# A change to a kernel

A Trainium2 kernel in raw Bass. Each change is traced through the code before it is run; then its result is given, and at the end why.

## The inputs

From the reference program:

~~~python
D_MODEL = 1024
BATCH = 1
SEQ = 512
DEPTH = 2
CHUNK = 64
Q_BLOCK = 128
HEAD_DIM = 64
N_HEADS_TOTAL = D_MODEL // HEAD_DIM
N_HEADS_B = N_HEADS_TOTAL // 4
N_HEADS_A = (N_HEADS_TOTAL - N_HEADS_B) // 2
N_HEADS_C = N_HEADS_TOTAL - N_HEADS_A - N_HEADS_B
DIFF_QK_DIM = HEAD_DIM // 2
DIFF_V_DIM = HEAD_DIM
WIDTH_A = N_HEADS_A * HEAD_DIM
WIDTH_B = N_HEADS_B * DIFF_V_DIM
WIDTH_C = N_HEADS_C * HEAD_DIM
B_QK_WIDTH = N_HEADS_B * 2 * DIFF_QK_DIM
D_MIX = WIDTH_A + WIDTH_B + WIDTH_C
IN_COLS = 3 * WIDTH_A + 2 * B_QK_WIDTH + WIDTH_B + 3 * WIDTH_C
LEFT_CHUNKS = 8
BAND = (LEFT_CHUNKS + 1) * CHUNK
REL_CLIP = 128
D_FF = 2816
NORM_EPS = 1e-6
NEG_INF = -1e30
FFN_RESIDUAL_WEIGHT = 0.5
N_META = 16
GROUP_HEAD_DIM = 64
D_MIX_2 = D_MODEL
ATTN_HEADS = 8
ATTN_HEAD_DIM = 64
D_ATTN = ATTN_HEADS * ATTN_HEAD_DIM
D_CONV = D_MIX_2 // 4
D_SC = D_MIX_2 - D_ATTN - D_CONV
CONV_KERNEL = 31
SC_KERNEL = 3
FFN_KERNEL = 3
RMS_EPS = 1e-6
LN_EPS = 1e-5
D_IN = sum(IN_SPLITS)
def setup_inputs(seed=0):
    out = dict(first_inputs(seed))
    for name, value in second_inputs(seed + 1).items():
        if name != "x":
            out[name + "_2"] = value
    return out
def setup_inputs(seed=0):
    import zlib
    import numpy as np
    out = dict(_drawn_inputs(seed))
    spreads = {}
    factors = {'diff_lambda_q1': 2.984,
     'diff_lambda_k1': 7.104,
     'a_dw_b_2': 4.28,
     'a_ln_g_2': 2.871,
     'a_ln_b_2': 8.0}
    for name, (base, spread) in spreads.items():
        noise = np.random.default_rng([zlib.crc32(name.encode()), seed]).standard_normal(out[name].shape)
        drawn = base * np.exp(spread * noise) if base else spread * noise
        out[name] = __import__('jax').numpy.asarray(drawn.astype(out[name].dtype))
    for name, factor in factors.items():
        out[name] = (out[name] * factor).astype(out[name].dtype)
    return out
~~~

## The kernel

This version passes the check below. Parts that the changes do not touch are left out, as marked.

~~~python
import math
from contextlib import ExitStack
import concourse.bass as bass
from concourse import mybir
F32 = mybir.dt.float32
F32R = mybir.dt.float32r
ALU = mybir.AluOpType
ACT = mybir.ActivationFunctionType
AX = mybir.AxisListType
P = 128
D = 1024
KD = D // P
FF = 2816
KF = FF // P
SEQ = 512
META = 16
LEAD = 4
LAYERS = 2
PAIR = 2 * P
# ... lines 20 to 31 left out
KINDS = "AAABBCCC"
# ... lines 33 to 37 left out
UNITS1 = 32
# ... lines 39 to 60 left out
QB = 5
# ... lines 62 to 103 left out
def schedule1():
    n = UNITS1
    steps = [Step() for s in range(n + LAG1 + 1)]
    for s, st in enumerate(steps):
        st.pv = []
# ... lines 109 to 114 left out
        if s > LAG1:
            st.pv = [s - LAG1 - 1]
            if st.pv[0] % 4 == 3:
                st.pairs = [st.pv[0] // 4]
# ... lines 119 to 126 left out
    for st in steps:
        st.parts = [st.tiles[0:2], st.tiles[2:4], st.tiles[4:]]
        st.done_in = [[g for g, t in part if t == 7] for part in st.parts]
        st.done = [g for part in st.done_in for g in part]
# ... lines 131 to 133 left out
    order = []
    for st in steps:
# ... lines 136 to 143 left out
TEV1 = t_events1(STEPS1)
# ... lines 145 to 159 left out
def schedule2():
    steps = [Step() for s in range(UNITS2 + 3)]
    items = [("h", g, hf, t) for g in range(8, PW2) for hf in range(2) for t in range(8)]
    for s, st in enumerate(steps):
        st.sc = s if s < UNITS2 else None
        st.tr = s - 2 if 2 <= s < UNITS2 + 2 else None
        st.pv = s - 3 if s >= 3 else None
        st.vt = s // QB if s % QB == 1 and s < UNITS2 else None
        st.sums = SUMS_STEP.get(s, (None, None, None))
# ... lines 169 to 171 left out
        st.parts = [tiles[:a], tiles[a:c], tiles[c:]]
        st.pw = False
# ... lines 174 to 181 left out
    for st in steps:
        parts = [i for part in st.parts for i in part]
        st.halves = [(i[1], i[2]) for i in parts if i[0] == "h" and i[3] == 7]
        st.done = [g for g, hf in st.halves if hf == 1] + ([PW2] if ("w", 1, 1) in parts else [])
    return steps
def t_events2(steps):
    order = []
    for st in steps:
# ... lines 190 to 197 left out
    return sum(k is not None for st in STEPS2[:step] for k in st.sums)
# ... lines 199 to 230 left out
def program(nc, I, out):
    with ExitStack() as ctx:
# ... lines 233 to 236 left out
        TM = SEQ + META
# ... lines 238 to 252 left out
        ident = sb("ident", [P, P])
# ... lines 254 to 258 left out
        later = sb("later", [P, P])
# ... lines 260 to 267 left out
        tbias_dram = nc.dram_tensor("tbias_scratch", (LAYERS * 6, P, SEQ), F32).ap()
        rev_dram = nc.dram_tensor("rev_scratch", (LAYERS * 6, 640), F32).ap()
        ps = ctx.enter_context(nc.psum_tensor("ps", [P, 8, 512], F32))
# ... lines 271 to 285 left out
        m1 = Record()
        m1.ohi = ab("m1_ohi", [P, KD, SEQ], F32R)
        m1.olo = ab("m1_olo", [P, KD, SEQ], F32R)
        m1.q = [ab(f"m1_q{i}", [P, SEQ]) for i in range(2)]
        m1.k = [ab(f"m1_k{i}", [P, SEQ]) for i in range(2)]
        m1.vt = [ab(f"m1_vt{i}", [P, SEQ]) for i in range(2)]
        m1.v = [ab(f"m1_v{i}", [P, 4, P]) for i in range(2)]
        m1.w = [ab(f"m1_w{i}", [P, 4, SEQ]) for i in range(3)]
        m1.scan = ab("m1_scan", [P, 2, SEQ + 1])
        m1.pt = [ab(f"m1_pt{i}", [P, 2, 4, P]) for i in range(2)]
        m1.slope = ab("m1_slope", [P, 4, P], F32R)
        m1.nmax = [ab(f"m1_nmax{i}", [P, 4]) for i in range(3)]
        m1.sums = [ab(f"m1_sums{i}", [P, 4]) for i in range(3)]
        m1.inv = [ab(f"m1_inv{i}", [P, 4]) for i in range(3)]
        m1.c1 = [ab(f"m1_c1{i}", [P, 2]) for i in range(3)]
        m1.nlam = ab("m1_nlam", [P, 1])
        tb = y[:, :, :].rearrange("p k t -> p (k t)")[:, 0:6 * SEQ].rearrange("p (h c) -> p h c", h=6)
        m1.ob, m1.sqb, m1.rb = tb[:, 0:2, :], tb[:, 2:4, :], tb[:, 4:6, :]
# ... lines 304 to 323 left out
        m2.pt = [ab(f"m2_pt{i}", [P, 2, 4, P]) for i in range(2)]
# ... lines 325 to 375 left out
        def semaphores(b):
# ... lines 377 to 389 left out
            s.scores_free = sem(f"{b}_scores_free")
# ... lines 391 to 468 left out
        s_rev, s_revd, s_tbias, s_mask = sem("s_rev"), sem("s_revd"), sem("s_tbias"), sem("s_mask")
# ... lines 470 to 474 left out
        CR = 2
# ... lines 476 to 493 left out
        def gain(col, l, c):
            return par[:, bass.ds(l * KD + (col + c), 1)]
        def load_raw(sp, b, g, slot, src, shape):
# ... lines 497 to 499 left out
            sp.dma_start(dst, src.rearrange("(k p) c -> p k c", p=P)).then_inc(b.s.weights_landed[slot], 16)
        def split_hi(act, b, g, g2, slot, n=1024, into=None):
# ... lines 502 to 505 left out
            act.activation(into[:, 0:n], raw[slot][:, 0:n], ACT.Copy).then_inc(b.s.weights_hi, 1)
# ... lines 507 to 515 left out
        def tile_mm(pe, b, bank, slot, wcol, hi, lo, first, last):
            wh, wl = (whi[slot], wlo[slot]) if isinstance(slot, int) else slot
            wh, wl = wh[:, wcol:wcol + P], wl[:, wcol:wcol + P]
            for n, (t0, w) in enumerate(halves(b)):
                o = ps[:, bank + n, 0:w]
                pe.matmul(o, wh, hi[:, t0:t0 + w], start=first, stop=False)
# ... lines 522 to 556 left out
        def part_mm(pe, o, wh, wl, hi, lo, first, last):
            pe.matmul(o, wh, hi, start=first, stop=False)
# ... lines 559 to 580 left out
        def pe_first(pe, b, g, gb, tiles):
            def view(bank, h, apart=False):
                t0, w = IN[g][h]
                return ps[:, bank, t0:t0 + w] if b.nh == 1 and not apart else ps[:, bank + h, 0:w]
# ... lines 585 to 624 left out
        def act_norm(act, idx, bank, dst, bias=None):
            act.wait_ge(e.norm_sums, idx)
            src, log = (ps[:, bank, 0:dst.shape[1]], dst) if isinstance(bank, int) else (
                bank, dst.rearrange("p (a t) -> p a t", a=2))
            act.activation(log, src, ACT.Ln, bias=eps[:, :] if bias is None else bias,
# ... lines 630 to 636 left out
        def act_pre_norm(act, g, h):
            t0, w = IN[g][h]
            act_norm(act, pre(g, h), sum_bank(g, f"pre {h}") if KIND[g][1] == "1" else spare(g, h), r[:, t0:t0 + w])
            if KIND[g] == "F1":
                act.activation(ye[:, t0:t0 + w], ps[:, sum_bank(g, f"pre {h}"), 0:w], ACT.Copy,
                               bias=EPS * EPS * D / P, scale=EPS / P).then_inc(e.eps_made, 1)
        def act_x_hi(act, g, col, h, p):
# ... lines 644 to 646 left out
            for c in (2 * p, 2 * p + 1):
                ins = act.activation(xhi[:, c, t0:t0 + w], x[:, c, c0:c0 + w], ACT.Copy, scale=gain(col, LAYER[g], c))
# ... lines 649 to 672 left out
        def pool_y(pool, b, g):
            def add(dst, src):
                pool.tensor_tensor(dst, dst, src, ALU.add).then_inc(e.y_summed, 1)
# ... lines 676 to 696 left out
        def act_yevac(act, b, g, m, post_col):
# ... lines 698 to 704 left out
            for o in range(2):
                c = 2 * m + o
                ins = act.activation(tview(b, y[:, c, OFF[g]:OFF[g] + b.T]), pview(b, obank(g, m, o)), ACT.Copy,
                                     scale=gain(post_col, LAYER[g], c))
            ins.then_inc(e.out_free, 1)
        def act_ypart(act, b, g, gb, nq, m, h, post_col):
# ... lines 711 to 720 left out
            b0, step = obank(g, m, 0) + h, obank(g, m, 1) - obank(g, m, 0)
            for o in range(2):
                ins = act.activation(sq[o][:, t0:t0 + w], ps[:, b0 + o * step, 0:w], ACT.Square)
            ins.then_inc(e.y_squared, 1)
            for o in range(2):
                c = 2 * m + o
                ins = act.activation(y[:, c, y0:y0 + w], ps[:, b0 + o * step, 0:w], ACT.Copy,
# ... lines 728 to 773 left out
            load_raw(sp, b, f.gb(0) + 1, 1, up_rows(0, 1), (4, PAIR))
            sp.dma_start(raw2[:, :].rearrange("p (k c) -> p k c", k=4),
                         up_rows(0, 2).rearrange("(k p) c -> p k c", p=P)).then_inc(s_raw2, 16)
            sp_params(sp)
            sp.dma_start(relin[:, :], I["rel_bias"].rearrange("l h r -> (l h) r")).then_inc(s_ld[3], 16)
            for i, n_ in enumerate(["diff_lambda_q1", "diff_lambda_k1", "diff_lambda_q2", "diff_lambda_k2"]):
                sp.dma_start(lam_in[:, i, :, :].rearrange("p l d -> p (l d)"),
                             I[n_].rearrange("l d -> (l d)").partition_broadcast(P)).then_inc(s_ld[4], 16)
            load_raw(sp, b, f.gb(0) + 3, 1, up_rows(0, 3), (4, PAIR))
            with nc.allow_non_contiguous_dma(reason="sixteen forget biases"):
                sp.dma_start(bf[:, :], I["b_forget_2"].rearrange("l h -> h l")).then_inc(s_ld[5], 16)
        def sp_ffn(sp, b, l, f, first=False):
            def up_rows(i, q):
                W = f.gate if q < 2 else f.up
                return W[bass.ds(l * D + (q % 2) * 512, 512), bass.ds(i * PAIR + f.upoff * (q // 2), PAIR)]
            if first:
                sp_first(sp, b, f, up_rows)
                for q in range(4):
                    load_raw(sp, b, f.gb(l) + 4 + q, q % 2, up_rows(1, q), (4, PAIR))
                sp.wait_ge(s_rev, 2)
                sp.dma_start(rev_dram, rev[:, :]).then_inc(s_revd, 16)
            with sp.Fori(2 if first else 0, UP_ITERS) as i:
                for q in range(4):
# ... lines 797 to 809 stand in the diff
            first = q % 2 == 0
            if first:
                pe.wait_ge(b.s.hidden_free, f.ev(l) + 2 * i + q // 2 + 1)
            apart = isinstance(i, int) and i == 0 and not b.conv
            for o in range(2):
                if o == 1 and between is not None:
                    between()
                for kk in range(4):
                    k = 4 * (q % 2) + kk
                    bank, wcol = 4 * (q // 2) + 2 * o, kk * PAIR + o * P
                    if apart:
                        for h, (t0, w) in enumerate(IN[0]):
                            ins = part_mm(pe, ps[:, bank + h, 0:w], whi[q % 2][:, wcol:wcol + P],
                                          wlo[q % 2][:, wcol:wcol + P], xhi[:, k, t0:t0 + w], xlo[:, k, t0:t0 + w],
                                          False, kk == 3)
                        continue
                    ins = tile_mm(pe, b, bank, q % 2, wcol,
                                  xhi[:, k, :], xlo[:, k, :], first and kk == 0, not first and kk == 3)
            ins.then_inc(b.s.granules_done, 1)
        def pe_strassen(pe, b, l, f, i, q, count):
            n = f.hb(l) // KF
            pe.wait_ge(b.s.weights_split, f.gb(l) + 4 * i + q + 1 + CR)
            pe.wait_ge(b.s.sums_split, STRASSEN_GRAN * n + count)
# ... lines 833 to 836 left out
            b0, s2 = 4 * (q // 2), q % 2
# ... lines 838 to 847 left out
            for a in range(2):
                kp = 2 * (q % 2) + a
                for bank, h, first, last, wt, mv in (
# ... lines 851 to 857 left out
                    ins = part_mm(pe, ps[:, b0 + bank, h * hw:h * hw + hw], *wt, *mv,
                                  s2 == 0 and a == 0 and first, s2 == 1 and a == 1 and last)
# ... lines 860 to 938 left out
        def act_ffn(act, b, g, f):
# ... lines 940 to 943 left out
            def first_tap(i, up):
                for o in range(2):
                    act.wait_ge(b.s.up_in, 2 * f.hb(l) + 4 * i + 2 * up + o + 1)
                    act.activation(S[2 + 2 * up + o][:, 0:b.T], S[o][:, 2:2 + b.T], ACT.Copy,
                                   scale=tap(l, 2, 2 * i + o, up)).then_inc(b.s.last_tap, 1)
            n = f.hb(l) // KF
            def sums_hi(count, q):
                act.wait_ge(b.s.sums_made, STRASSEN_GRAN * n + count)
                act.activation(sumhi[q % 2][:, :], wsum[:, :], ACT.Copy).then_inc(b.s.sums_hi, 1)
            def hidden_hi(k):
                act.wait_ge(b.s.hidden_done, f.hb(l) + k + 1)
                act.activation(hhi[:, k, 0:b.T], hf[:, k, 0:b.T], ACT.Copy,
                               scale=-1.0 if k >= 2 * FIRST and k % 2 == 0 else 1.0).then_inc(b.s.hidden_hi, 1)
            def blocks_hi(i, q, count):
                act.wait_ge(b.s.weights_landed[q % 2], 16 * (f.gb2(l) + 2 * i + q // 2) + 16)
                act.wait_ge(b.s.granules_done, gb + 4 * i + q + 1)
                act.activation(blocks(whi[q % 2]), blocks(raw[q % 2]), ACT.Copy).then_inc(b.s.weights_hi, 1)
                sums_hi(count, q)
            def corner(i):
                act.wait_ge(b.s.granules_done, gb + 4 * i + 4 + CR)
                act.wait_ge(b.s.hidden_free, f.ev(l) + 2 * i + 1 + CR)
                act.activation(S[0][:, SEQ // 2:SEQ], ps[:, 4, 0:SEQ // 2], ACT.Copy).then_inc(b.s.corner_out, 1)
            def x_scaled():
                for c in range(KD):
                    ins = act.activation(xg[:, c, :], x[:, c, OFF[g]:OFF[g] + SEQ], ACT.Copy,
                                         scale=gain(PRE[KIND_AT[g]], l, c))
                ins.then_inc(b.s.x_scaled, 1)
            def t_hi(*cs):
                for c in cs:
                    j = T_ORDER[c]
                    act.wait_ge(b.s.t_made, 4 * n + c + 1)
                    act.activation(thi[:, j, :, :], tsum[:, j, :, :], ACT.Copy).then_inc(b.s.t_hi, 1)
# ... lines 976 to 981 left out
            def hidden(i):
# ... lines 983 to 985 left out
                for o in range(2):
                    act.wait_ge(b.s.hidden_done, f.hb(l) + 2 * i + o + 1)
                    act.activation(hhi[:, bass.ds(2 * i + o, 1), 0:b.T].rearrange("p a t -> p (a t)"),
                                   S[4 + o][:, 0:b.T], ACT.Copy).then_inc(b.s.hidden_hi, 1)
# ... lines 990 to 1039 left out
        def out_hi(act, b, g, gb, gb2, qs, j):
# ... lines 1041 to 1051 left out
            elif m == late and q == 0:
                act.wait_ge(b.s.pv_done, (LAYER[g] + 1) * (UNITS1 if b.n == 1 else UNITS2))
            split_hi(act, b, gb + j, gb2 + j // 2, j % 2, n, into)
        def act_out(act, b, g, gb, gb2, qs, first=2):
# ... lines 1056 to 1065 left out
            for j in range(nq * late):
                if j == nq:
                    act.preload_act_table_set("natural_log_exp_and_others")
                if first <= j + 2 < nq * late + 2 * (KIND[g][0] == "F"):
# ... lines 1070 to 1125 left out
        def dve_ffn(dve, b, g, f, ch):
# ... lines 1127 to 1148 left out
            def combine(count):
                hw = SEQ // 2
                b0, d = 4, 4
                def both(bank):
                    return ps[:, b0 + bank, :].rearrange("p (a t) -> p a t", a=2)
                row = TM + META
# ... lines 1155 to 1157 left out
                cross = flat[:, (d - 1) * row:(d + 1) * row + 2 * hw].rearrange("p (a t) -> p a t", a=2)[:, :, row:row + hw]
# ... lines 1159 to 1165 left out
                ch(dve.tensor_tensor(S[d][:, hw:SEQ], ps[:, b0 + 2, hw:SEQ], u[:, 0, :], ALU.add))
# ... lines 1167 to 1234 left out
            def hidden(i):
                dve.wait_ge(b.s.silu_done, f.hb(l) + 2 * i + 2)
                dve.tensor_tensor(hf[:, bass.ds(2 * i, 2), 0:SEQ], SS[:, 4:6, 0:SEQ], SS[:, 2:4, 0:SEQ],
# ... lines 1238 to 1252 left out
            def own_lo(i):
                for o in range(2):
                    dve.wait_ge(b.s.hidden_hi, f.hb(l) + 2 * i + o + 1)
                    h = bass.ds(2 * i + o, 1)
# ... lines 1257 to 1336 left out
        def dve_out(dve, b, g, gb, qs, ch, first=2):
            nq = len(qs)
            for j in range(first, DOWN_PAIRS * nq):
# ... lines 1340 to 1352 left out
        def act_first(act):
# ... lines 1354 to 1363 left out
            act.activation(whi[2][:, :], raw2[:, :], ACT.Copy).then_inc(b1.s.weights_hi, 1)
# ... lines 1365 to 1368 left out
                    act_x_square(act, 0, h, p)
        def tap(l, k, chunk, up):
            return par[:, bass.ds(l * 132 + chunk + (PAR_FCW + 44 * k + 22 * up), 1)]
        def ffn1(which):
            g0 = 0 if which == 0 else FFN_GRAN + MIX1_GRAN
            return Ffn(
                gb=lambda l: l * b1.GL + g0,
                gb2=lambda l: l * (b1.GL // 2) + g0 // 2,
                ev=lambda l: l * b1.evf_layer + 2 * UP_ITERS * which, hb=lambda l: l * 2 * KF + KF * which,
                gate=I[f"ffn{which + 1}_w_gate"].rearrange("l d f -> (l d) f"),
                up=I[f"ffn{which + 1}_w_up"].rearrange("l d f -> (l d) f"), upoff=0,
                down=I[f"ffn{which + 1}_w_down"].rearrange("l f d -> (l f) d"))
        f1, f2 = ffn1(0), ffn1(1)
        mgb = lambda l: l * b1.GL + FFN_GRAN
        mgb2 = lambda l: l * (b1.GL // 2) + FFN_GRAN // 2
        win1 = I["w_in"].rearrange("l d f -> (l d) f")
        wout1 = I["w_out"].rearrange("l d f -> (l d) f")
        def sp_mix1(sp, l):
            b = b1
            for p in range(8):
                for j in range(3):
                    g = 3 * p + j
                    src = win1[bass.ds(l * D, D), QKV1[p][j]:QKV1[p][j] + P]
# ... lines 1392 to 1398 stand in the diff
                                         s_tb[h // 2], 16)
            sp_wout(sp, b, l, mgb(l) + 24, wout1)
        def sp_wout(sp, b, l, gb, W):
            for m in range(DOWN_PAIRS):
                for q in range(2):
                    src = W[bass.ds(l * D + q * 512, 512), m * PAIR:(m + 1) * PAIR]
                    load_raw(sp, b, gb + 2 * m + q, q, src, (4, PAIR))
        def gbank1(g):
            return g if g < 4 else g % 2
        def sbank(u, h, m):
            return 4 + 2 * h + m if KINDS[u // 4] == "B" else 4 + 2 * (u % 2) + h
# ... lines 1410 to 1415 stand in the diff
            U = l * UNITS1
            TE = l * len(TEV1)
            def gtile(g, t):
                if t == 0:
                    pe.wait_ge(s.weights_split, mgb(l) + g + 1 + CR)
                    if g > 3:
                        pe.wait_ge(s.columns_out, l * 24 + g + 1)
                ins = tile_mm(pe, b, gbank1(g), g % 2, t * P, xhi[:, t, :], xlo[:, t, :], t == 0, t == 7)
                if t == 7:
                    ins.then_inc(s.granules_done, 1)
            def otile(g, t):
                q = g - 24
                o, kk = (t // 4, t % 4) if q == 0 else (t % 2, t // 2)
                if t == 0:
                    pe.wait_ge(s.weights_split, mgb(l) + g + 1 + CR)
                if q == 0 and kk == 0:
                    pe.wait_ge(s.columns_out, l * 24 + 23 + o + CR)
                k = 4 * q + kk
                if o == 0 or q == 0:
                    pe.wait_ge(s.o_hi_out, l * 8 + k + 2)
                    pe.wait_ge(s.o_lo_out, l * 8 + k + 2)
                    if KINDS[k] == "B":
                        pe.wait_ge(s.b_lo, l + 1)
                ins = tile_mm(pe, b, obank(sub, 0, o), g % 2, kk * PAIR + o * P, m1.ohi[:, k, :], m1.olo[:, k, :],
                              k == 0, k == 7)
                if t == 7:
                    ins.then_inc(s.granules_done, 1)
            def fill(tiles):
                for g, t in tiles:
                    (gtile if g < 24 else otile)(g, t)
            def scores(u):
# ... lines 1447 to 1452 stand in the diff
                    for m in range(maps):
                        a = 64 * h + rows * m
                        ins = pe.matmul(ps[:, sbank(u, h, m), 0:n], m1.q[p % 2][a:a + rows, P * j:P * j + P],
                                        m1.k[p % 2][a:a + rows, 0:n], start=True, stop=(maps == 1))
                if kind == "B":
                    pe.wait_ge(s.slopes, l + 1)
                    for h in range(2):
                        for m in range(2):
                            ins = pe.matmul(ps[:, sbank(u, h, m), 0:n], m1.slope[:, 2 * (p - 3) + h, :],
                                            distr[:, SEQ - n:SEQ], start=False, stop=True)
                ins.then_inc(s.scores_done, 1)
            def vtrans(p):
                e = TEV1["v", p]
                pe.wait_ge(s.columns_out, l * 24 + 3 * p + 3 + CR)
                pe.wait_ge(s.transposed_out, TE + e + 1)
                for t in range(4):
                    ins = pe.transpose(ps[:, 2, P * t:P * t + P], m1.vt[p % 2][:, P * t:P * t + P], ident[:, :])
                ins.then_inc(s.transposed, 1)
            def ptrans(u, h):
# ... lines 1472 to 1480 stand in the diff
                pe.wait_ge(s.transposed_out, TE + TEV1["p", u, 1] + 2)
                if u == 0:
                    pe.wait_ge(s.columns_out, l * 24 + 4 + CR)
                if j == 0:
                    pe.wait_ge(s.o_hi_out, l * 8 + p + 1)
                    pe.wait_ge(s.o_lo_out, l * 8 + p + 1)
                for t in range(j + 1):
                    for h in range(2):
                        ins = pe.matmul(ps[64 * h:64 * h + 64, 3, P * j:P * j + P],
                                        m1.v[p % 2][:, t, 64 * h:64 * h + 64], m1.pt[u % 2][:, h, t, :],
                                        start=(t == 0), stop=(t == j))
                ins.then_inc(s.pv_done, 1)
            def norm_sums(c):
                pe.wait_ge(s.b_act_steps, l * 2 + 1)
                pe.wait_ge(s.transposed_out, TE + TEV1["x", c] + 1)
                ins = pe.matmul(ps[:, 2, :], bd[:, :], m1.sqb[:, c, :], start=True, stop=True)
                ins.then_inc(s.transposed, 1)
            if l == 0:
                pe_constants(pe)
            pe_first(pe, b, sub, mgb(l), [[(gbank1(g), t * P, t, t == 0, t == 7) for t in range(8)] for g in range(3)])
# ... lines 1501 to 1506 stand in the diff
                    fill(st.tiles[4:])
                if st.sc is not None:
# ... lines 1509 to 1518 stand in the diff
                    norm_sums(0)
                if st.vt is not None:
                    vtrans(st.vt)
                if st.sc != 0:
                    fill(st.parts[2])
                if st.extra is not None:
                    norm_sums(1)
            for t in range(4, 8):
                otile(25, t)
            pe_out(pe, b, sub, mgb(l) + 24, OUT_Q, m1.ohi, m1.olo, begun=1)
        def act_mix1(act, l):
            b, s = b1, b1.s
            sub = l * 3 + 1
            U = l * UNITS1
            TE = l * len(TEV1)
            def hi_split(g):
                split_hi(act, b, mgb(l) + g, mgb2(l) + g // 2, g % 2)
            hi_split(3)
            split_hi(act, b, mgb(l) + 4, mgb2(l) + 2, 0, into=whi[0])
            act_pre_norm(act, sub, 0)
            act_pre_norm(act, sub, 1)
            def outputs(p_):
                act.wait_ge(s.pv_done, U + 4 * p_ + 4)
                if KINDS[p_] == "B":
                    act.activation(m1.ob[:, p_ - 3, :], ps[:, 3, :], ACT.Copy).then_inc(s.o_hi_out, 1)
                    if p_ == 4:
                        act.wait_ge(s.o_hi_out, l * 8 + p_ + 2)
                        act.activation(m1.sqb[:, :, :], m1.ob[:, :, :], ACT.Square).then_inc(s.b_act_steps, 1)
                else:
                    act.activation(m1.ohi[:, p_, :], ps[:, 3, :], ACT.Copy).then_inc(s.o_hi_out, 1)
            def transposed(v, h):
                nn = unit1(v)[3]
# ... lines 1551 to 1558 stand in the diff
                    act.wait_ge(s.max_done, l * MAX1 + u + 1)
                    for i in range(2):
                        w = m1.w[u % 3][:, i, 0:n]
                        ins = act.activation(w, w, ACT.Exp, bias=m1.nmax[u % 3][:, i:i + 1],
                                             accum_out=m1.sums[u % 3][:, i:i + 1])
                    ins.then_inc(s.exp_done, 1)
                    return
                act.wait_ge(s.transposed, TE + TEV1["p", u - 3, 1] + 1)
                for h in range(2):
                    act.wait_ge(s.max_done, l * MAX1 + 12 + 2 * (u - 12) + h + 1)
                    for m in range(2):
                        ins = act.activation(m1.w[u % 3][:, 2 * m + h, 0:n], ps[:, sbank(u, h, m), 0:n], ACT.Exp,
                                             bias=m1.nmax[u % 3][:, 2 * h + m:2 * h + m + 1],
                                             accum_out=m1.sums[u % 3][:, 2 * m + h:2 * m + h + 1])
                ins.then_inc(s.exp_done, 1)
                act.wait_ge(s.exp_done, U + u + 1)
                act.sem_inc(s.scores_free, 1)
            def sigmoids(u):
                p, j, kind, n = unit1(u)
                w = m1.w[u % 3]
                act.wait_ge(s.scores_done, U + u + 1)
                act.wait_ge(s.transposed, TE + TEV1["p", u - 3, 1] + 1)
                S_ = ps[:, sbank(u, 0, 0):sbank(u, 0, 0) + 2, 0:n]
                act.activation(w[:, 0:2, 0:n], S_, ACT.Sigmoid)
                act.activation(w[:, 2:4, 0:n], S_, ACT.Sigmoid, scale=-1.0).then_inc(s.exp_done, 1)
                act.wait_ge(s.exp_done, U + u + 1)
                act.sem_inc(s.scores_free, 1)
            for h in range(4):
                ins = act.activation(m1.slope[:, h, :], ident[:, :], ACT.Copy, scale=-SLOPE[h])
            ins.then_inc(s.slopes, 1)
# ... lines 1589 to 1601 stand in the diff
                    outputs(p_)
                for g in st.done_in[1]:
                    if g < 24:
                        hi_split(g + 2)
                if st.vt is not None:
                    act.wait_ge(s.transposed, TE + TEV1["v", st.vt] + 1)
                    act.activation(m1.v[st.vt % 2][:, :, :].rearrange("p a b -> p (a b)"), ps[:, 2, :],
                                   ACT.Copy).then_inc(s.transposed_out, 1)
                for g in st.done_in[2]:
                    if g < 24:
                        hi_split(g + 2)
                if st.extra is not None:
                    for c in range(2):
                        act.wait_ge(s.transposed, TE + TEV1["x", c] + 1)
                        act.activation(m1.rb[:, c, :], ps[:, 2, :], ACT.Ln, bias=eps[:, :],
                                       scale=1.0 / 64).then_inc(s.transposed_out, 1)
                    act.wait_ge(s.transposed_out, TE + TEV1["x", 1] + 2)
                    act.activation(m1.rb[:, :, :], m1.rb[:, :, :], ACT.Exp, scale=-0.5).then_inc(s.b_act_steps, 1)
                if n_step == B_NORM + 2:
                    act.wait_ge(s.b_scaled, l + 1)
                    for c in range(2):
                        ins = act.activation(m1.ohi[:, 3 + c, :], m1.ob[:, c, :], ACT.Copy,
                                             scale=par[:, bass.ds(l + PAR_SUBLN, 1)])
                    ins.then_inc(s.b_hi, 1)
            act_out(act, b, sub, mgb(l) + 24, mgb2(l) + 12, OUT_Q)
        def dve_mix1(dve, l, ch):
            b, s = b1, b1.s
            sub = l * 3 + 1
            U = l * UNITS1
            TE = l * len(TEV1)
            def evac(g):
# ... lines 1633 to 1635 left out
                factor = (B_SCALE if KINDS[p] == "B" else 0.125) if j == 0 else 1.0
# ... lines 1637 to 1643 left out
            ch(dve.tensor_copy(m1.nlam[:, 0:1], nlam[:, bass.ds(l, 1)]))
            def weights(u):
                p, j, kind, n = unit1(u)
                w, inv, c1 = m1.w[u % 3], m1.inv[u % 3], m1.c1[u % 3]
                dve.wait_ge(s.exp_done, U + u + 1)
# ... lines 1649 to 1654 left out
            def probabilities(u):
# ... lines 1656 to 1658 left out
                if kind != "B":
                    dve.wait_ge(s.exp_done, U + u + 1)
# ... lines 1661 to 1666 left out
                elif kind == "B":
# ... lines 1668 to 1685 left out
            def logits(u):
# ... lines 1687 to 1693 left out
                dve.wait_ge(s.scores_done, U + u + 1)
                if kind == "A":
                    if u >= 3:
                        dve.wait_ge(s.transposed, TE + TEV1["p", u - 3, 1] + 1)
                    b0 = sbank(u, 0, 0)
                    ch(dve.tensor_tensor(w[:, 0:2, 0:n], ps[:, b0:b0 + 2, 0:n], tb[:, 2 * p:2 * p + 2, SEQ - n:SEQ],
                                         ALU.add))
                    ch.wait()
                    dve.sem_inc(s.scores_free, 1)
                    dve.tensor_reduce(nmax[:, 0:2], w[:, 0:2, 0:n], AX.X, ALU.max, negate=True).then_inc(s.max_done, 1)
                else:
                    for h in range(2):
                        b0 = sbank(u, h, 0)
                        dve.tensor_reduce(nmax[:, 2 * h:2 * h + 2], ps[:, b0:b0 + 2, 0:n], AX.X, ALU.max,
                                          negate=True).then_inc(s.max_done, 1)
            def outputs(p_):
                dve.wait_ge(s.o_hi_out, l * 8 + p_ + 2)
                if KINDS[p_] == "B":
# ... lines 1712 to 1715 left out
            for n_step, st in enumerate(STEPS1):
                last = n_step - 1 if 0 < n_step <= UNITS1 else None
                if last is not None:
                    if KINDS[last // 4] == "B":
# ... lines 1720 to 1722 left out
                if st.sc is not None and KINDS[st.sc // 4] != "C":
                    logits(st.sc)
                if last is not None and KINDS[last // 4] == "B":
# ... lines 1726 to 1738 left out
                if n_step == B_NORM + 4:
                    dve.wait_ge(s.b_scaled, l + 1)
                    dve.wait_ge(s.b_hi, l + 1)
                    dve.scalar_tensor_tensor(out=m1.olo[:, 3:5, :], in0=m1.ob[:, :, :],
                                             scalar=par[:, bass.ds(l + PAR_SUBLN, 1)],
# ... lines 1744 to 1761 left out
        def sp_mix2(sp, l):
            for g in range(OUT2):
                if g == PW2:
                    load_raw(sp, b2, g2b(l) + g, g % 2, pw2[bass.ds(l * 2 * P, 2 * P), :], (2, PAIR))
                    continue
                c0 = COLS2[col2(g)]
                row = l * D if c0 else l * KD * P
                load_raw(sp, b2, g2b(l) + g, g % 2, win2[bass.ds(row, D), c0:c0 + P], (8, P))
            for m in range(DOWN_PAIRS):
                for j, q in enumerate(OUT2_ORDER):
                    src = wout2[bass.ds(l * D + q * 512, 512), m * PAIR:(m + 1) * PAIR]
                    load_raw(sp, b2, g2b(l) + OUT2 + 2 * m + j, j, src, (4, PAIR))
# ... lines 1774 to 1789 left out
        def pe_mix2(pe, l):
            b, s = b2, b2.s
            sub = 3 * LAYERS + 2 * l
            U = l * UNITS2
            TE = l * len(TEV2)
# ... lines 1795 to 1831 left out
            def omm(m, o, k, first, last):
                j = OUT2_ORDER.index(k // 4)
                wcol = (k % 4) * PAIR + o * P
                return tile_mm(pe, b, obank(sub, m, o), j if m == 0 else home(sub, m, j), wcol, m2.ohi[:, k, :],
                               m2.olo[:, k, :], first, last)
            def otile(o, k):
# ... lines 1838 to 1842 left out
                elif k == 0:
                    pe.wait_ge(s.exp_done, U + UNITS2)
                return omm(0, o, k, k == 0, k == 3)
            def scores(u):
# ... lines 1847 to 1850 left out
                else:
                    pe.wait_ge(s.exp_done, U + u)
# ... lines 1853 to 1871 left out
            def vtrans(p, n_step):
                e = TEV2["v", p]
                pe.wait_ge(s.columns_out, l * NCOL + QKV2[p] + 3 + CR)
                pe.wait_ge(s.transposed_out, TE + e + 1)
                pe.wait_ge(s.sums_read, XE + sums_before(n_step) + 1)
                pe.transpose(ps[0:2 * META, 7, 0:P], m2.vt16[p % 2][:, :], ident[:, :])
                for t in range(4):
                    t0 = META + P * t
                    ins = pe.transpose(ps[:, 2, P * t:P * t + P], m2.vt[p % 2][:, t0:t0 + P], ident[:, :])
# ... lines 1881 to 1883 left out
            def ptrans(u, h, n_step):
                p, qb, t0, nq, n = unit2(u)
                if h == 0:
                    pe.wait_ge(s.probs_done, U + u + 1)
                pe.wait_ge(s.transposed_out, TE + TEV2["p", u, h] + 1)
                if h == 0:
                    bank, c0 = tail_bank(qb)
                    if bank == 6:
                        pe.wait_ge(s.sums_read, XE + sums_before(n_step) + 1)
                    ins = pe.transpose(ps[0:2 * META, bank, c0:c0 + P], m2.wf[u % 3][:, 0:2 * META], ident[:, :])
                for t in range(qb):
                    ins = pe.transpose(ps[:, 2, P * t:P * t + P],
                                       m2.w[u % 3][:, h, META + P * t:META + P * t + P], ident[:, :])
                ins.then_inc(s.transposed, 1)
            def pv(u):
                p, qb, t0, nq, n = unit2(u)
                pe.wait_ge(s.transposed_out, TE + TEV2["p", u, 1 if qb else 0] + 2)
                if qb == 0:
                    pe.wait_ge(s.transposed_out, TE + TEV2["v", p] + 2)
                if qb < 2:
                    pe.wait_ge(s.o_hi_out, l * 8 + 2 * p + qb + 1)
                c0 = P * max(qb - 1, 0)
                ins = pe.matmul(ps[:, 3, c0:c0 + nq], m2.v16[p % 2][:, :], m2.pt16[u % 2][:, 0:nq],
                                start=True, stop=(qb == 0))
                for t in range(qb):
                    for h in range(2):
                        ins = pe.matmul(ps[64 * h:64 * h + 64, 3, c0:c0 + nq], m2.v[p % 2][:, t, 64 * h:64 * h + 64],
                                        m2.pt[u % 2][:, h, t, :], start=False, stop=(t == qb - 1))
                ins.then_inc(s.pv_done, 1)
            def sums(k, n_step):
# ... lines 1914 to 1923 left out
                if n_step >= UNITS2:
                    pe.wait_ge(s.exp_done, U + UNITS2)
                if n_step > UNITS2:
                    pe.wait_ge(s.transposed_out, TE + TEV2["p", UNITS2 - 1, 0] + 2)
                for bank, (t0, w) in zip((SUMS_BANK, SUMS_BANK + 1), halves(b)):
                    for j, src in enumerate(srcs):
                        ins = pe.matmul(ps[:, bank, 0:w], mat[:, 0:P], src[:, t0:t0 + w],
# ... lines 1931 to 1941 left out
            for n_step, st in enumerate(STEPS2):
                if st.tr is not None:
                    ptrans(st.tr, 0, n_step)
# ... lines 1945 to 1947 left out
                if st.pv is not None:
                    pv(st.pv)
                if st.sums[0] is not None:
                    sums(st.sums[0], n_step)
                if st.tr is not None and unit2(st.tr)[1] > 0:
                    ptrans(st.tr, 1, n_step)
# ... lines 1954 to 1966 left out
            pe.wait_ge(s.transposed_out, TE + len(TEV2) + 1)
# ... lines 1968 to 1982 left out
        def act_mix2(act, l):
            b, s = b2, b2.s
            sub = 3 * LAYERS + 2 * l
            U = l * UNITS2
            TE = l * len(TEV2)
# ... lines 1988 to 2001 left out
            for g in range(2, 8):
                if g > 2:
                    hi_split(g + 2)
                if g == 3:
                    act.wait_ge(s.forget_sums, l + 1)
                    for a in (0, 64):
                        ins = act.activation(m2.nfx[a:a + 8, :], m2.nf, ACT.Copy)
# ... lines 2009 to 2013 left out
            def transposed(v, h):
                p, qb, t0, nq, n = unit2(v)
                act.wait_ge(s.transposed, TE + TEV2["p", v, h] + 1)
                if h == 0 and v >= 2:
                    act.wait_ge(s.pv_done, U + v - 1)
                if h == 0:
                    src = ps[0:2 * META, 6, 0:P] if qb == QB - 1 else ps[0:2 * META, 2, 3 * P:4 * P]
                    ins = act.activation(m2.pt16[v % 2][:, :], src, ACT.Copy)
                if qb:
                    ins = act.activation(m2.pt[v % 2][:, h, 0:qb, :].rearrange("p a b -> p (a b)"),
                                         ps[:, 2, 0:P * qb], ACT.Copy)
                ins.then_inc(s.transposed_out, 1)
            def norm(u):
                n = unit2(u)[4]
                act.wait_ge(s.inv_done, U + u + 1)
                for h in range(2):
                    w = m2.w[u % 3][:, h, 0:n]
                    ins = act.activation(w, w, ACT.Copy, scale=m2.inv[u % 3][:, h:h + 1])
                ins.then_inc(s.probs_done, 1)
            def exps(u):
                n = unit2(u)[4]
                act.wait_ge(s.max_done, U + u + 1)
                if u >= 3:
                    v = u - 3
                    act.wait_ge(s.transposed, TE + TEV2["p", v, 1 if unit2(v)[1] else 0] + 1)
# ... lines 2039 to 2043 left out
            def outputs(v):
                p, qb, t0, nq, n = unit2(v)
                if qb in (0, QB - 1):
                    act.wait_ge(s.pv_done, U + v + 1)
                    dst, src = (y[:, p, 0:META], ps[:, 3, 0:META]) if qb == 0 else (y[:, p, META:TM], ps[:, 3, :])
                    act.activation(dst, src, ACT.Copy).then_inc(s.o_hi_out, 1)
            def square(c):
                t = head_tile(c)
                if c == 3:
                    act.wait_ge(s.head_scaled, l * 8 + 2)
                    act.wait_ge(s.pv_done, U + UNITS2)
# ... lines 2055 to 2077 left out
            def hi(c):
                act.wait_ge(s.head_scaled, l * 8 + HEADS_ORDER.index(c) + 1)
                act.activation(m2.ohi[:, c, :], y[:, c, :], ACT.Copy,
                               scale=gain(PAR_HEADG, l, c)).then_inc(s.head_hi, 1)
            def pw_out(o):
                act.wait_ge(s.granules_done if o else s.pw_done, g2b(l) + PW2 + 1 + CR if o else l + 1)
                act.activation(tview(b, y[:, 4 + o, :]), pview(b, 0), ACT.Copy).then_inc(s.pw_out, 1)
            for n_step, st in enumerate(STEPS2):
# ... lines 2086 to 2110 left out
                if st.vt is not None:
                    act.wait_ge(s.transposed, TE + TEV2["v", st.vt] + 1)
                    act.activation(m2.v16[st.vt % 2][:, :], ps[0:2 * META, 7, 0:P], ACT.Copy)
                    act.activation(m2.v[st.vt % 2][:, :, :].rearrange("p a b -> p (a b)"), ps[:, 2, :],
                                   ACT.Copy).then_inc(s.transposed_out, 1)
                if st.pv is not None:
                    if st.pv == UNITS2 - 1:
                        square(3)
                    outputs(st.pv)
# ... lines 2120 to 2126 left out
                if n_step == LN_STEP + 3:
                    act.wait_ge(s.ln_scaled, l + 1)
                    for c in range(2):
                        ins = act.activation(aconv[:, c, :], aconv[:, c, :], ACT.Silu,
                                             bias=par[:, bass.ds(l * 2 + (PAR_LNB + c), 1)],
                                             scale=par[:, bass.ds(l * 2 + (PAR_LNG + c), 1)])
                    ins.then_inc(s.ln_silu, 1)
                    act.wait_ge(s.ln_silu, 2 * l + 1)
                    act.activation(m2.ahi[:, :, :], aconv[:, :, :], ACT.Copy).then_inc(s.ln_silu, 1)
# ... lines 2136 to 2142 left out
        def dve_mix2(dve, l, ch):
            b, s = b2, b2.s
            sub = 3 * LAYERS + 2 * l
            U = l * UNITS2
            TE = l * len(TEV2)
# ... lines 2148 to 2165 left out
            def evac(g):
                dve.wait_ge(s.granules_done, g2b(l) + g + 1 + CR)
                rows = 8 if g == 0 else P
                src = ps[0:rows, gbank(g):gbank(g) + 2, 0:b.w]
# ... lines 2170 to 2173 left out
                if g in QKV2:
                    ins = dve.scalar_tensor_tensor(out=dst, in0=src, scalar=0.125, in1=rr, op0=ALU.mult, op1=ALU.mult)
                else:
                    ins = dve.tensor_tensor(dst, src, rr, ALU.mult)
# ... lines 2178 to 2195 left out
            def short_conv(c, part):
# ... lines 2197 to 2199 left out
                for k in ((2,), (1,), (0,))[part]:
                    w = par[:, bass.ds(l * 6 + (PAR_SCW + 2 * k + c), 1)]
# ... lines 2202 to 2211 left out
            def depthwise(n):
                for t, c in DW_OPS[dw_at[0]:dw_at[0] + n]:
                    w = par[:, bass.ds(l * 2 * TAPS + (PAR_DW + 2 * t + c), 1)]
                    src, dst = apad[:, c, t:t + TM], aconv[:, c, :]
                    if t == 0:
                        dve.tensor_scalar(dst, src, w, par[:, bass.ds(l * 2 + (PAR_DWB + c), 1)], ALU.mult,
                                          ALU.add).then_inc(s.dw_taps, 1)
                    else:
                        dve.wait_ge(s.dw_taps, l * len(DW_OPS) + 2 * (t - 1) + c + 1)
                        dve.scalar_tensor_tensor(out=dst, in0=src, scalar=w, in1=dst, op0=ALU.mult,
# ... lines 2222 to 2233 left out
            dve.tensor_scalar(m2.u, m2.u, bf[:, bass.ds(l, 1)], None, ALU.add).then_inc(s.forget_in, 1)
# ... lines 2235 to 2259 left out
            def largest(u):
                n = unit2(u)[4]
                dve.wait_ge(s.scores_done, U + u + 1)
# ... lines 2263 to 2273 left out
            for n_step, st in enumerate(STEPS2):
                if 0 < n_step <= UNITS2:
                    u = n_step - 1
                    dve.wait_ge(s.exp_done, U + u + 1)
# ... lines 2278 to 2373 left out
        def pool_masks(pool):
            pool.memset(ident[:, :], 0.0).then_inc(s_mask, 1)
            pool.wait_ge(s_mask, 1)
            pool.affine_select(out=ident[:, :], in_=ident[:, :], compare_op=ALU.not_equal, fill=1.0, base=0,
# ... lines 2378 to 2391 left out
        def dve_setup(dve, ch):
# ... lines 2393 to 2396 left out
            for b in (b1, b2):
                dve.sem_inc(b.s.hidden_free, CR)
                dve.sem_inc(b.s.columns_out, CR)
                dve.sem_inc(b.s.scores_free, CR)
# ... lines 2401 to 2462 left out
        def act_constants(act):
            act.wait_ge(s_const, 1)
            act.activation(identr[:, :], ident[:, :], ACT.Copy).then_inc(s_round, 1)
            for i in range(4):
                a = 32 * i
                act.activation(sel[a:a + 32, :], ident[a:a + 32, a:a + 8], ACT.Copy).then_inc(s_round, 1)
# ... lines 2469 to 2471 left out
            act.activation(negr[:, :], negc[:, :], ACT.Copy).then_inc(s_round, 1)
            act.activation(distr[:, :], dist[:, :], ACT.Copy).then_inc(s_round, 1)
        def pe_setup(pe):
# ... lines 2475 to 2477 left out
            for h, ld in enumerate((s_ld[1], s_ld[6])):
                if h == 1:
                    pe.wait_ge(s_ld[0], 16 * 6)
                    pe.transpose(ps[:, 7, 0:PSIZE[0]], prow[0][0:PSIZE[0], :],
                                 ident[0:PSIZE[0], 0:PSIZE[0]]).then_inc(s_pt, 1)
                pe.wait_ge(ld, 16)
                for c in range(KD):
                    if h == 1 and c == 6:
                        pe.wait_ge(s_pc, 1)
                    for a in range(2):
                        t0 = P * (2 * (c % 2) + a)
                        ins = pe.transpose(ps[:, 4 * h + c // 2, t0:t0 + P], xin[:, 2 * h + a, P * c:P * c + P],
                                           ident[:, :])
                    if c % 2:
                        ins.then_inc(s_xt, 1)
        def pe_params(pe):
            pe.wait_ge(s_ld[2], 16 * NLD_PAR)
            pe.wait_ge(e.x_new, 2)
            for c in range(KD):
                ins = pe.transpose(ps[:, 1, META * c:META * c + META], metain[:, P * c:P * c + P],
                                   ident[0:META, 0:META])
            ins.then_inc(s_xt, 1)
            pe.wait_ge(e.x_new, 4)
            for i in range(1, 6):
                n_ = PSIZE[i]
                c0 = PCOL[i] - PSIZE[0]
                pe.transpose(ps[:, 3, c0:c0 + n_], prow[i][0:n_, :], ident[0:n_, 0:n_]).then_inc(s_pt, 1)
# ... lines 2505 to 2510 left out
        def _(sp):
            for l in range(LAYERS):
                sp_ffn(sp, b1, l, f1, first=(l == 0))
# ... lines 2514 to 2540 left out
        def _(act):
# ... lines 2542 to 2550 left out
            for a in range(4):
                for h in range(2 if a < 2 else 1):
                    act.wait_ge(s_ot, 2 * a + h + 1)
                    act.activation(xout[:, a, 512 * h:512 * h + 512], ps[:, 2 * a + h, :], ACT.Copy).then_inc(s_oh, 1)
# ... lines 2555 to 2569 left out
        def _(pe):
# ... lines 2571 to 2580 left out
            for a in range(4):
                for h in range(2):
                    for c in range(4):
# ... lines 2584 to 2587 left out
                        ins = pe.transpose(ps[:, 2 * a + h, P * c:P * c + P], x[:, 4 * h + c, t0:t0 + P], ident[:, :])
# ... lines 2589 to 2610 left out
~~~

## The check

Each version is built for the chip and then run in the instruction-level simulator with its race detector on. The run must end, and the outputs must be finite and agree with the reference within bounds. A version can fail by a data race, a semaphore race, a deadlock, NaN or inf, wrong values, a read of memory that it has not written, or a refusal by the build. The simulator fills memory that was never written with NaN and refuses most reads of bytes that still belong to an earlier tile.

## Change 1, to the kernel above

~~~diff
--- before.py
+++ after.py
@@ -797,13 +797,15 @@
                     load_raw(sp, b, f.gb(l) + 4 * i + q, q % 2, up_rows(i, q), (4, PAIR))
             if first:
                 sp.wait_ge(s_revd, 16)
-                b0 = rev_dram[0:1, P - 1:P]
-                src = bass.AP(tensor=b0.tensor, offset=b0.offset, ap=[[640, 12], [-1, P], [1, SEQ]])
-                sp.dma_start(tbias_dram, src).then_inc(s_tbias, 16)
             for m in range(DOWN_PAIRS):
                 for q, k in enumerate(DOWN_Q):
                     src = f.down[bass.ds(l * FF + q * 512, k * P), m * PAIR:(m + 1) * PAIR]
                     load_raw(sp, b, f.gb(l) + UP_GRAN + 6 * m + q, q % 2, src, (k, PAIR))
+                    if first and m in (1, 2):
+                        row = 6 * (m - 1) + q
+                        b0 = rev_dram[row:row + 1, P - 1:P]
+                        src = bass.AP(tensor=b0.tensor, offset=b0.offset, ap=[[640, 1], [-1, P], [1, SEQ]])
+                        sp.dma_start(tbias_dram[row:row + 1, :, :], src).then_inc(s_tbias, 16)
         def pe_up_granule(pe, b, l, f, i, q, between=None):
             g = f.gb(l) + 4 * i + q
             pe.wait_ge(b.s.weights_split, g + 1 + CR)
@@ -1392,7 +1394,7 @@
                     load_raw(sp, b, mgb(l) + g, g % 2, src, (8, P))
                 if p == 1:
                     sp.wait_ge(e.norm_sums, pre(3 * l + 1, 1))
-                    sp.wait_ge(s_tbias, 16)
+                    sp.wait_ge(s_tbias, 12 * 16)
                     for h in (0, 2, 4):
                         sp.dma_start(tb[:, h:h + 2, :],
                                      tbias_dram[l * 6 + h:l * 6 + h + 2, :, :].rearrange("h p c -> p h c")).then_inc(
@@ -1410,6 +1412,10 @@
         def unit1(u):
             p, j = divmod(u, 4)
             return p, j, KINDS[p], P * (j + 1)
+        def apart(u):
+            return all(KINDS[v // 4] != "B" for v in (u + 1, u + 2) if v < UNITS1)
+        def tbank(u, h):
+            return 4 + 2 * ((u + 1) % 2) if h == 1 and apart(u) else 2
         def pe_mix1(pe, l):
             b, s = b1, b1.s
             sub = l * 3 + 1
@@ -1447,6 +1453,8 @@
                 p, j, kind, n = unit1(u)
                 pe.wait_ge(s.columns_out, l * 24 + 3 * p + 2 + CR)
                 pe.wait_ge(s.scores_free, U + u + (2 if "B" in KINDS[p] + KINDS[max(u - 1, 0) // 4] else 1))
+                if u >= 3 and apart(u - 3):
+                    pe.wait_ge(s.transposed_out, TE + TEV1["p", u - 3, 1] + 2)
                 maps = 2 if kind == "B" else 1
                 rows = 64 // maps
                 for h in range(2):
@@ -1472,9 +1480,13 @@
                 p, j, kind, n = unit1(u)
                 if h == 0:
                     pe.wait_ge(s.probs_done, U + u + 1)
-                pe.wait_ge(s.transposed_out, TE + TEV1["p", u, h] + 1)
+                if h == 1 and apart(u):
+                    pe.wait_ge(s.scores_free, U + min(u + 2, UNITS1) + 1)
+                else:
+                    pe.wait_ge(s.transposed_out, TE + TEV1["p", u, h] + 1)
                 for t in range(j + 1):
-                    ins = pe.transpose(ps[:, 2, P * t:P * t + P], m1.w[u % 3][:, h, P * t:P * t + P], ident[:, :])
+                    ins = pe.transpose(ps[:, tbank(u, h), P * t:P * t + P], m1.w[u % 3][:, h, P * t:P * t + P],
+                                       ident[:, :])
                 ins.then_inc(s.transposed, 1)
             def pv(u):
                 p, j, kind, n = unit1(u)
@@ -1501,6 +1513,10 @@
             for st in STEPS1:
                 for u in st.tr:
                     ptrans(u, 0)
+                    if apart(u):
+                        ptrans(u, 1)
+                for u in st.pv:
+                    pv(u)
                 if st.sc == 0:
                     fill(st.tiles[:4])
                     pe_pre_sum(pe, sub, 1)
@@ -1509,10 +1525,9 @@
                     scores(st.sc)
                 if st.sc != 0:
                     fill(st.parts[0])
-                for u in st.pv:
-                    pv(u)
                 for u in st.tr:
-                    ptrans(u, 1)
+                    if not apart(u):
+                        ptrans(u, 1)
                 if st.sc != 0:
                     fill(st.parts[1])
                 if st.extra is not None:
@@ -1551,8 +1566,8 @@
                 act.wait_ge(s.transposed, TE + TEV1["p", v, h] + 1)
                 if v >= 2:
                     act.wait_ge(s.pv_done, U + v - 1)
-                act.activation(m1.pt[v % 2][:, h, :, :].rearrange("p a b -> p (a b)")[:, 0:nn], ps[:, 2, 0:nn],
-                               ACT.Copy).then_inc(s.transposed_out, 1)
+                act.activation(m1.pt[v % 2][:, h, :, :].rearrange("p a b -> p (a b)")[:, 0:nn],
+                               ps[:, tbank(v, h), 0:nn], ACT.Copy).then_inc(s.transposed_out, 1)
             def exps(u):
                 p, j, kind, n = unit1(u)
                 if kind == "A":
@@ -1589,13 +1604,16 @@
             for n_step, st in enumerate(STEPS1):
                 for v in st.tr:
                     transposed(v, 0)
+                    if apart(v):
+                        transposed(v, 1)
                 for g in st.done_in[0]:
                     if g < 24:
                         hi_split(g + 2)
                 if st.sc is not None and KINDS[st.sc // 4] == "C":
                     sigmoids(st.sc)
                 for v in st.tr:
-                    transposed(v, 1)
+                    if not apart(v):
+                        transposed(v, 1)
                 if st.sc is not None and KINDS[st.sc // 4] != "C":
                     exps(st.sc)
                 for p_ in st.pairs:
~~~

### Trace

1. Diff, in order.
- `sp_ffn`: one `tbias_dram` DMA becomes twelve, one per row, each adding 16 to `s_tbias`.
- `sp_mix1`: the wait on `s_tbias` goes from 16 to 12*16.
- New `apart(u)` and `tbank(u, h)`: the h=1 transposes may go to PSUM bank 4 or 6 instead of 2.
- `scores`: a new wait on `transposed_out` for unit u-3.
- `ptrans`: for h=1 and apart, the `transposed_out` wait is replaced by `scores_free >= U + min(u + 2, UNITS1) + 1`; the output bank is `tbank`.
- PE loop: `ptrans(u, 1)` moves up when apart, and `pv` moves in front of `scores`.
- `transposed`: ACT reads `tbank`.
- ACT loop: `transposed(v, 1)` moves up when apart.

2. The bias DMAs. `row = 6 * (m - 1) + q` needs six q per m; the granule index `6 * m + q` agrees, and 2816 rows in 512-row pieces make six. Rows are 0..5 for m=1 and 6..11 for m=2. The source offset is 640*row + 127 - p + c, so within a row it spans 0..638, inside 640. The destination is `[1, P, SEQ]`, disjoint between rows. All issues follow `sp.wait_ge(s_revd, 16)`. The DMAs share one semaphore, and the Trainium skill warns that a partial count over DMAs in flight proves nothing; here the wait is for the full 192, so every increment is in. Layer 1 finds it already at 192. This closes.

3. Which units are apart. `KINDS` gives A for u 0..11, B for 12..19, C for 20..31. `apart(9)` looks at 10 and 11: true. `apart(10)` sees 12: false. It stays false to 18. `apart(19)` looks at 20, 21: true. 30 and 31 are true. `tbank(u, 1)` is 4 when u+1 is even and 6 when odd. `sbank(v, 0, 0)` for A and C is 4 + 2*(v%2), so the transpose goes into the h=0 score bank of units of parity u+1: u-1, u+1 and u+3.

4. Event order. Does moving `ptrans(u, 1)` break `TEV1`? The relative order on PE before was p0, p1, then x0, v, x1; it is the same now, and ACT keeps p0, p1, v, x. The numbering holds.

5. Moved `pv`. It waits on `TEV1["p", u, 1] + 2`. The transposes of that unit were issued one step earlier, and ACT evacuates them without needing this step's scores. For j=0 it waits on `o_hi_out`, which ACT gives in the preceding step's `outputs`. No cycle appears.

6. Next writer of the borrowed bank: does `scores(u)` overwrite the transpose before ACT reads it? Unit u-3 used bank 4 + 2*((u-2)%2), unit u's own bank, and the new wait for `TEV1["p", u - 3, 1] + 2` is that evacuation. For B unit 12 the wait is on unit 9, the last apart one before it. For two transposes in one bank, `scores(u + 1)` waited on u-2 before `ptrans(u, 1)`; for u=31, `ptrans(31, 0)` has waited for the evacuation of unit 30, later than 29. This closes.

7. The previous user of the bank. `LAG1` is in a left-out line. `pv` runs at s-LAG1-1. Three `w` slots, `sigmoids(u)` formerly ahead of `transposed(v, 1)` and waiting for the transposes of u-3, and the sibling `schedule2` with `tr = s - 2`, `pv = s - 3` all fit a lag of 2. Then `ptrans(u, 1)` stands at step u+2, after `scores(u + 1)` and before `scores(u + 2)`. Its bank holds the scores of unit u+1, so unit u+1 must have been read.

8. The counter. `dve.sem_inc(b.s.scores_free, CR)` starts it at 2, and each unit adds 1. So after units 0..k the value is U + k + 3. Check against passing code: `scores(u)` for a non-B unit that follows a non-B unit waits for U + u + 1, meaning units to u-2, its own bank's last user. For B it is U + u + 2, meaning all units to u-1. Both fit. The new wait for u=20 is U + 23, met once units 0..20 are free. Unit 21, whose scores lie in banks 6 and 7, would need U + 24; `tbank(20, 1)` is 4 + 2*(21%2) = 6. The wait is one short. At u=30 it is U + 33, units 0..30, with bank 6 holding unit 31. At u=31 the target is bank 4, last used by unit 30, and U + 33 covers it.

9. Does another wait cover unit u+1? For C units the reader is ACT, in `sigmoids(u + 1)`: two activations over `ps[:, sbank(u, 0, 0):... + 2, 0:n]`, then `scores_free`. PE at step u+2 first runs `ptrans(u, 0)`, which waits for `probs_done` of u and the preceding transpose evacuation. The printed wait in `probabilities(u)` is `exp_done >= U + u + 1`, unit u only. The preceding evacuation is usually `transposed(u - 1, 1)`, which ACT issues at step u+1 ahead of `sigmoids(u + 1)`. So neither waits for unit u+1. The `scores(u + 1)` wait covers u-1, not u+1. A v-transpose evacuation after the sigmoids could order a few steps, but only the steps with `st.vt`.

10. For A units the reader is DVE in `logits(u + 1)`, and `probabilities(u)` may sit behind it in DVE program order; those lines are left out, so A may be covered. That does not help C, where `logits` is not called.

11. Real timing for u=22, j=2. After `scores(23)`, PE has `fill` parts, then `ptrans(22, 0)` as soon as unit 22's probabilities exist, then `ptrans(22, 1)` into bank 4 + 2*(23%2) = 6. ACT may still be in `sigmoids(23)`, each activation covering 2*512 columns of banks 6 and 7. A TensorE write beside a ScalarE read in one bank and quadrant is a PSUM collision by the Trainium skill, and the second sigmoid would also read transposed data.

12. Weighing. The DMA split, event order, later bank reuse and moved `pv` close. No wait above is beyond what the counter reaches, so a hang is not indicated. Step 9 leaves a PE write and an ACT read of bank 4 or 6 unordered for C units, with wrong values only as a consequence. The hidden `LAG1` and left-out DVE lines keep some doubt. The forecast is a data race in PSUM.

Verdict before the run: it fails with a data race (chance of passing: 10 in 100).

### Result

The version was refused by the build.

~~~text
ValueError: I-140: neuron-cc cannot compile the DMA traced at kernel.py:808. Its source access pattern on rev_scratch is [[-1, 128], [1, 512]] ([step, count] in elements, after Bass reshaped it to match the other side), starting at element 127. Dim 0 has a step of -1, and only a later dim may step backwards through DRAM. Issue one DMA for each step of dim 0, or copy in forward order and reorder afterwards (a matmul with a flipped identity reverses the partitions of finite values).
  line 2627, in kernel: r = run_bass_kernel_spmd(nc, [arrays], core_ids=[0])
~~~

## Trying a fix

The build refuses the DMA at kernel.py:808, the new `sp.dma_start(tbias_dram[row:row + 1, :, :], src)`. Its source is written `[[640, 1], [-1, P], [1, SEQ]]`, but the message shows `[[-1, 128], [1, 512]]` from element 127: the dimension of count 1 is gone, so the backward step leads, and only a later one may step backwards. The old pattern `[[640, 12], ...]` kept 640 in front. One row per DMA set off the refusal; of the source pattern, step 2 checked only the offsets. The repair needs at least two rows in each leading dimension while keeping the copies spread among the weight loads. Issuing at even `q` with `row = 6 * (m - 1) + q` covers pairs 0, 2, 4 and 6, 8, 10: six DMAs, so the wait in `sp_mix1` becomes `6 * 16`. No other printed source has this slip.

~~~diff
--- before.py
+++ after.py
@@ -802,9 +802,9 @@
                     src = f.down[bass.ds(l * FF + q * 512, k * P), m * PAIR:(m + 1) * PAIR]
                     load_raw(sp, b, f.gb(l) + UP_GRAN + 6 * m + q, q % 2, src, (k, PAIR))
-                    if first and m in (1, 2):
+                    if first and m in (1, 2) and q % 2 == 0:
                         row = 6 * (m - 1) + q
                         b0 = rev_dram[row:row + 1, P - 1:P]
-                        src = bass.AP(tensor=b0.tensor, offset=b0.offset, ap=[[640, 1], [-1, P], [1, SEQ]])
-                        sp.dma_start(tbias_dram[row:row + 1, :, :], src).then_inc(s_tbias, 16)
+                        src = bass.AP(tensor=b0.tensor, offset=b0.offset, ap=[[640, 2], [-1, P], [1, SEQ]])
+                        sp.dma_start(tbias_dram[row:row + 2, :, :], src).then_inc(s_tbias, 16)
         def pe_up_granule(pe, b, l, f, i, q, between=None):
             g = f.gb(l) + 4 * i + q
@@ -1395,5 +1395,5 @@
                 if p == 1:
                     sp.wait_ge(e.norm_sums, pre(3 * l + 1, 1))
-                    sp.wait_ge(s_tbias, 12 * 16)
+                    sp.wait_ge(s_tbias, 6 * 16)
                     for h in (0, 2, 4):
                         sp.dma_start(tb[:, h:h + 2, :],
~~~

With count 2 the step of 640 stays in front, as in the accepted pattern of twelve rows. Six increments of 16 give exactly 96, and the pairs cover rows 0 to 11 once. The refusal should go. It may have hidden the fault of steps 8 and 9: the `scores_free` wait in `ptrans` is likely one unit short, so a PSUM race on bank 4 or 6 is the probable next result. Chance of passing: 22 in 100.

The patched version failed with a data race.

~~~text
PsumBankConflict: PSUM bank conflict (core 0): DVE READ(ps) and the earlier PE WRITE(ps) both use PSUM bank 4, partitions 0-31, and nothing orders them: the earlier instruction is PE instruction #2404 and engine DVE is only synchronized with PE instructions through #2386. Two engines may not access one 2048-byte PSUM bank within the same 32-partition quadrant at the same time, reads included and whether or not their bytes overlap (here partitions 0-127 on PE and 0-127 on DVE): the bank is one single-ported RAM per partition and the hardware does not arbitrate. On trn2 the NEFF runs to completion and NRT reports TRAINIUM_NC_ERROR_TYPE_PSUM_COLLISION (NRT_EXEC_COMPLETED_WITH_ERR, code 1004), a colliding read can return corrupted data and a colliding Activation or DVE write is mostly dropped; measured for every pairing of a PE write, an Activation read or write and a DVE read or write in one block, clean across quadrants and across banks. Order the two with a semaphore wait, or put them on different banks. (neuron-cc's scheduler fences such pairs, in a pass concourse does not run; Tile 
~~~

### A second try, on top of the first

The first cause is confirmed: the refusal is gone, and the fault of steps 7 to 9, which it hid, shows. On bank 4 the message sets PE write #2404 against a later DVE READ, with DVE synchronized through #2386. Likely the write is `ptrans(u, 1)` for an odd A unit, and the read is `logits(u + 1)`. At u=1, `tbank` gives 4, where unit 2 has its scores, but the wait asks U + 4: from `CR` = 2, only units 0 and 1 are free. So step 10's hope for A fails. The repair needs U + min(u + 2, UNITS1) + CR: units through u+1, or all 32 at the end. The wait belongs in `ptrans`, before the write, and serves readers on DVE and ACT. The `scores` waits count correctly.

~~~diff
--- before.py
+++ after.py
@@ -1482,5 +1482,5 @@
                     pe.wait_ge(s.probs_done, U + u + 1)
                 if h == 1 and apart(u):
-                    pe.wait_ge(s.scores_free, U + min(u + 2, UNITS1) + 1)
+                    pe.wait_ge(s.scores_free, U + min(u + 2, UNITS1) + CR)
                 else:
                     pe.wait_ge(s.transposed_out, TE + TEV1["p", u, h] + 1)
~~~

At u=1 the wait now includes unit 2, and at u=30 and 31 it is U + 34, which 32 units reach. With the likely lag of 2, `scores(u + 1)` and its reader come a step before `ptrans(u, 1)`, so no cycle appears. A lag of 1 would deadlock, but the `min` argues against it. Banks 4 and 6 are then ordered both ways; a further hidden fault is the remaining doubt. Chance of passing: 88 in 100.

The patched version passed the check.

The first patch alone removed the refusal and left the race; with the second on top the check passes. The second was not run without the first, and the patched version was not run on a chip. The patch cures both faults: two rows keep a legal operand, and `+ CR` waits for the scores that `ptrans` overwrites. It gives up one-row DMAs for six pairs. The lag of 2 was guessed at left-out lines; the pass does exclude a lag of 1, where PE would wait for scores it had not yet issued.

## Why change 1 failed

The rule comes from the build: a backward step through DRAM may not stand in dim 0, and a leading dim of count 1 does not keep it out of there. Before the change, the same `[-1, P]` was protected by the leading `[640, 12]`.

The second fault has its own rule. A PE write and another engine's access to the same PSUM bank and 32-partition quadrant must be ordered, whichever bytes they use. Here the write must come after the read of the scores, and a counter wait does that only if its count includes that reader or an instruction ordered after it. Before the change, the h=1 transposes went to bank 2, and `scores`, which writes the banks of the scores, waits for counts that include their last user.

On a chip. The build refuses this version, so no program exists and nothing reaches a chip.

The trace in hindsight. Step 2 went wrong. It checked row indices, the span "0..638, inside 640", disjoint destinations and the semaphore total, then wrote "This closes". It never asked whether `[[640, 1], [-1, P], [1, SEQ]]` is a legal operand once the leading count is 1. The diff itself showed the count falling from 12 to 1 beside a negative step, which was the place to ask what dim 0 would be.

Steps 7 and 8 were right about the short wait, and the first try's run showed the race once the build accepted the DMA. The run named a DVE read on bank 4 but not the instruction's line; most likely it is `logits`, so the reader that step 10 thought might be covered was not. Steps 9 and 11 looked for the race in the C units, with ACT as reader; no run showed that one, though the same short count leaves it open. Step 12 repeated the error of step 2 when it said that the DMA split closes, so the verdict named a real fault, but not the one that stops this version first.

To carry over. When a DMA with a backward step in DRAM is split into smaller ones, check the pattern that remains after size-1 dims are dropped: by this build's message, dim 0 may not step backwards, so a leading count reduced to 1 can expose it. A refusal by the build can also hide a race, so a short wait found in the trace stays open until it is mended.
